# A change to a kernel

A Trainium2 kernel in raw Bass. Each change is traced through the code before it is run; then its result is given, and at the end why.

## The inputs

From the reference program:

~~~python
D_MODEL = 1024
BATCH = 1
SEQ = 512
DEPTH = 1
CHUNK = 64
D_MIX = D_MODEL
D_GMLP = D_MIX // 2
GMLP_GROUPS = 4
GMLP_GROUP_DIM = D_GMLP // GMLP_GROUPS
GMLP_BLOCK = 128
D_SB = D_MIX - D_GMLP
SB_HEADS = 8
SB_HEAD_DIM = D_SB // SB_HEADS
SB_QBLOCK = 128
N_EXPERTS = 64
TOP_K = 8
N_GROUPS = 8
TOPK_GROUPS = 4
D_EXPERT = D_MODEL // 4
D_SHARED = D_EXPERT
ROUTED_SCALE = 2.5
EPS = 1e-6
D_IN = 2 * D_GMLP + 3 * D_SB
kernel_name = 'hybrid_gmlp_stickbreak_moe_block'
_drawn_inputs = setup_inputs
def setup_inputs(seed: int = 0) -> dict:
    key = jax.random.key(seed)
    ks = jax.random.split(key, 24)
    n = lambda k, shape, s: jax.random.normal(k, shape, jnp.float32) * s
    L, D, E, F = DEPTH, D_MODEL, N_EXPERTS, D_EXPERT
    return {
        'x': n(ks[0], (BATCH, SEQ, D), 1.0),
        'c': n(ks[1], (BATCH, D), 1.0),
        'w_ada': n(ks[2], (L, D, 6 * D), 0.5 * D ** -0.5),
        'b_ada': n(ks[3], (L, 6 * D), 0.02),
        'g_pre_mix': 1.0 + n(ks[4], (L, D), 0.02),
        'w_in': n(ks[5], (L, D, D_IN), D ** -0.5),
        'ln_sgu_g': 1.0 + n(ks[6], (L, D_GMLP), 0.02),
        'ln_sgu_b': n(ks[7], (L, D_GMLP), 0.02),
        'w_spatial': n(ks[8], (L, GMLP_GROUPS, GMLP_BLOCK, GMLP_BLOCK), GMLP_BLOCK ** -0.5),
        'b_spatial': 1.0 + n(ks[9], (L, GMLP_GROUPS, GMLP_BLOCK), 0.1),
        'g_branch': 1.0 + n(ks[10], (L, D_MIX), 0.02),
        'w_out': n(ks[11], (L, D_MIX, D), D_MIX ** -0.5),
        'g_post_mix': 1.0 + n(ks[12], (L, D), 0.02),
        'g_pre_ffn': 1.0 + n(ks[13], (L, D), 0.02),
        'w_router': n(ks[14], (L, D, E), D ** -0.5),
        'router_bias': n(ks[15], (L, E), 0.01),
        'w_gate': n(ks[16], (L, E, D, F), D ** -0.5),
        'w_up': n(ks[17], (L, E, D, F), D ** -0.5),
        'w_down': n(ks[18], (L, E, F, D), F ** -0.5),
        'ws_gate': n(ks[19], (L, D, D_SHARED), D ** -0.5),
        'ws_up': n(ks[20], (L, D, D_SHARED), D ** -0.5),
        'ws_down': n(ks[21], (L, D_SHARED, D), D_SHARED ** -0.5),
        'g_post_ffn': 1.0 + n(ks[22], (L, D), 0.02),
    }
def setup_inputs(seed=0):
    import zlib
    import numpy as np
    out = dict(_drawn_inputs(seed))
    spreads = {}
    factors = {'g_pre_mix': 3.143,
     'ln_sgu_g': 6.824,
     'ln_sgu_b': 7.047,
     'g_branch': 4.027,
     'g_post_mix': 3.784,
     'g_post_ffn': 8.0}
    for name, (base, spread) in spreads.items():
        noise = np.random.default_rng([zlib.crc32(name.encode()), seed]).standard_normal(out[name].shape)
        drawn = base * np.exp(spread * noise) if base else spread * noise
        out[name] = __import__('jax').numpy.asarray(drawn.astype(out[name].dtype))
    for name, factor in factors.items():
        out[name] = (out[name] * factor).astype(out[name].dtype)
    return out
~~~

## The kernel

This version passes the check below. Parts that the changes do not touch are left out, as marked.

~~~python
from contextlib import ExitStack
import concourse.bass as bass
from concourse import mybir
F32 = mybir.dt.float32
F32R = mybir.dt.float32r
BF16 = mybir.dt.bfloat16
I32 = mybir.dt.int32
U32 = mybir.dt.uint32
ALU = mybir.AluOpType
ACT = mybir.ActivationFunctionType
AX_X = mybir.AxisListType.X
P = 128
D = 1024
T = 512
TT = T // P
KD = D // P
KH = KD // 2
WO_RING = 3
DG = 512
GROUPS = 4
HEADS = 8
HD = 64
CHUNK = 64
E = 64
TOPK = 8
EG = 8
EPG = E // EG
TOPG = 4
F = 256
KF = F // P
SCALE_ROUTED = 2.5
EPS = 1e-6
NEG = -1.0e30
CAP = 40.0
BANK = 512
OVER = TOPK * T // P
COLS = E + OVER + 2
VC = 6
BIG_ROW = 1 << 17
POOL_K = 2
def block_kernel(nc, x, c, w_ada, b_ada, g_pre_mix, w_in, ln_sgu_g, ln_sgu_b, w_spatial, b_spatial,
                 g_branch, w_out, g_post_mix, g_pre_ffn, w_router, router_bias, w_gate, w_up,
                 w_down, ws_gate, ws_up, ws_down, g_post_ffn, out):
    with ExitStack() as ctx:
        def sem(name):
            return ctx.enter_context(nc.semaphore(name))
        base = 16512
        def at(name, shape, dt, off):
            return nc.alloc_sbuf_tensor_at(name, shape, dt, offset=base + off)
        KB = 1024
# ... lines 51 to 53 left out
        yall = at("yall", [P, TT, 9, D], F32, 0)
# ... lines 55 to 89 left out
        hthi = at("hthi", [P, KD, P], F32R, 164 * KB)
# ... lines 91 to 107 left out
        def small(name, shape, dt):
            n = 1
            for s in shape[1:]:
                n *= s
            n *= 2 if dt == BF16 else 4
            t = at(name, shape, dt, smalls[0])
            smalls[0] += -(-n // 32) * 32
            return t
# ... lines 116 to 121 left out
        wspt = at("wspt", [P, GROUPS, P], F32, small0 + 3328)
# ... lines 123 to 179 left out
        ps = ctx.enter_context(nc.psum_tensor("ps", [P, 8 * BANK], F32))
        def bank(b, n=1):
            return ps[:, b * BANK:(b + n) * BANK]
        h_rows = nc.dram_tensor("h_rows", [T, D], F32, kind="Internal").ap()
        y_rows = nc.dram_tensor("y_rows", [9 * T, D], F32, kind="Internal").ap()
# ... lines 185 to 218 left out
        h1_dve = sem("h1_dve")
        wsp_tr = sem("wsp_tr")
        wsp_ok = sem("wsp_ok")
        proj_mm = sem("proj_mm")
        proj_ev = sem("proj_ev")
# ... lines 224 to 252 left out
        ssg_ok = sem("ssg_ok")
        sact_ok = sem("sact_ok")
        sat_tr = sem("sat_tr")
        sat_ev = sem("sat_ev")
# ... lines 257 to 278 left out
        gathered = sem("gathered")
        ht_tr = sem("ht_tr")
        hthi_ok = sem("hthi_ok")
        htlo_ok = sem("htlo_ok")
        gu_mm = sem("gu_mm")
        silu_ok = sem("silu_ok")
        act_ok = sem("act_ok")
        at_tr = sem("at_tr")
        acthi_ok = sem("acthi_ok")
        actlo_ok = sem("actlo_ok")
        dn_mm = sem("dn_mm")
        y_ok = sem("y_ok")
        idxs_ok = sem("idxs_ok")
        scattered = sem("scattered")
        v_loop = sem("v_loop")
        y_in = [sem(f"y_in{t}") for t in range(TT)]
        ysum_ok = sem("ysum_ok")
        out_ok = sem("out_ok")
        out_done = sem("out_done")
        ada_v = w_ada.rearrange("(p k) n -> p k n", k=KD)
        win_v = w_in.rearrange("(p k) n -> p k n", k=KD)
        wo_v = w_out.rearrange("(k p) n -> p k n", p=P)
        wg_v = w_gate.rearrange("e (p k) f -> e p (k f)", k=KD)
        wu_v = w_up.rearrange("e (p k) f -> e p (k f)", k=KD)
        wd_v = w_down.rearrange("e (p k) n -> e p (k n)", k=KF)
        y_v = y_rows.rearrange("(r t p) n -> t p r n", r=9, p=P)
        SC1, SH1, GA1, SC2, SH2, GA2 = 1, 0, 2, 4, 3, 5
        def ada_slot(n):
            slots = [m % 3 if m < 9 else m % 2 for m in range(n + 1)]
            same = [m for m in range(n + 1) if slots[m] == slots[n]]
            return slots[n], len(same), same[-2] if len(same) > 1 else None
        CHUNKS = [SC1, SH1, GA1, SC2, SH2, GA2]
        COLG = [DG, 0, 2 * DG, 2 * DG + 512, 2 * DG + 1024]
        PIECES = 2 * len(COLG)
        H1_BANK = [0, 1, 2, 3, 4, 5, 6, 4]
        H2_BANK = [6, 2, 0, 4]
        SH_BANK = [3, 0, 1, 3]
        ZOFF = {3: 0, 2: 512, 0: 896, 1: 1024}
        ZW = {t: P * (t + 1) for t in range(TT)}
        AOFF = {j: ZOFF[TT - 1 - j] for j in range(TT)}
        AW = {j: T - P * j for j in range(TT)}
        ST_X, ST_VS, ST_V, ST_G, ST_S, ST_O = range(6)
        def part(tile, slot, piece, c0, c1):
            if isinstance(slot, int):
                return tile[:, slot, piece, c0:c1]
            return tile[:, bass.ds(slot, 1), piece, c0:c1].rearrange("p s f -> p (s f)")
        def pair_out(ac, A, ct):
            ac.wait_ge(o_mm, 2 * ct + 2)
            if ct >= 1:
                ac.wait_ge(ss_mm, ct)
            A(sq[:, :], bank(6), ACT.Square)
            A(mixhi[1][:, ct, :], bank(6), ACT.Copy, scale=gb[:, 4 + ct:5 + ct]).then_inc(o_ev, 1)
        block = ctx.enter_context(nc.Block())
        @block.sync
        def _(sp):
# ... lines 334 to 357 left out
            def load_piece(e, slot, sems, p_):
                sp.dma_start(raw[:, slot, p_, :], (wg_v, wu_v, wd_v)[p_][bass.ds(e, 1)].rearrange("e p f -> p (e f)"))\
                  .then_inc(sems[p_], 16)
            def load(e, slot, sems, before):
                for p_ in range(3):
                    before(p_)
                    load_piece(e, slot, sems, p_)
            def freed(n):
                sp.wait_ge(lo_dve, n)
                sp.wait_ge(lo_pool, n)
# ... lines 368 to 388 left out
                    load(i * 2 + s, s, w_in_sem[s], lambda p_: freed(i * 6 + (3 * s - 5 + p_)))
            sp.wait_ge(over_ok, 1)
            n = sp.value_load(nover[0:1, 0:1], min_val=0, max_val=OVER)
            with sp.If(n > 0):
                with sp.Fori(0, n) as j:
                    e = sp.value_load(eid[0:1, bass.ds(j, 1)], min_val=0, max_val=E - 1)
                    load(e, 0, wx_in, lambda p_: freed(j * 3 + (3 * (E - 1) + 1 + p_)))
            sp.wait_ge(scattered, n * 16 + 16 * E)
            for t in range(TT):
                if t == 0:
                    sp.wait_ge(ysh_out[0], 16 * TT // 2)
                    sp.wait_ge(ysh_out[1], 16 * TT // 2)
                sp.dma_start(yall[:, t], y_v[t]).then_inc(y_in[t], 16)
            for t in range(TT):
                sp.wait_ge(out_ok, t + 1)
                sp.dma_start(out[t * P:(t + 1) * P, :], xs[:, t, :]).then_inc(out_done, 16)
            sp.wait_ge(out_done, 16 * TT)
        @block.gpsimd
        def _(gp):
            step = [0]
            def then(ins):
                step[0] += 1
                ins.then_inc(pool_step, 1)
                gp.wait_ge(pool_step, step[0])
            last_row, last_routed = gp.to_reg(T - 1), gp.to_reg(TOPK * T - 1)
            def pick(tile, op, fill, pattern, mult, base_=0):
                return gp.affine_select(out=tile, in_=tile, compare_op=op, fill=fill, base=base_,
                                        pattern=pattern, channel_multiplier=mult)
# ... lines 417 to 452 left out
            for j in range(2 * KD):
                gp.wait_ge(wohi_ok, j + 1)
                cols = slice((j % 2) * 512, (j % 2 + 1) * 512)
                gp.tensor_tensor(wolo[:, j // 2, cols], woraw[:, j % WO_RING], wohi[:, j // 2, cols].bitcast(F32),
                                 ALU.subtract).then_inc(wolo_ok, 1)
            gp.wait_ge(o_mm, HEADS)
            gp.wait_ge(a_ok, HEADS)
            gp.dma_start(wsgu[:, 0], ws_gate.rearrange("(p k) f -> p k f", k=KD)).then_inc(wsgu_in, 16)
            gp.dma_start(wsgu[:, 1], ws_up.rearrange("(p k) f -> p k f", k=KD)).then_inc(wsgu_in, 16)
# ... lines 462 to 472 left out
            def gather(b):
                gp.wait_ge(idx_ok, b + 1)
                gp.sem_inc(gather_go, 1)
                gp.indirect_dma_start(out=hg[:, :, :].rearrange("p k q -> p (k q)"), out_offset=None,
                                      in_=h_rows, in_offset=bass.IndirectOffsetOnAxis(ap=idxg[:, 0:1], axis=0),
                                      bounds_check=last_row, oob_is_err=False).then_inc(gathered, 16)
            def scatter(b):
                gp.wait_ge(y_ok, b + 1)
                gp.wait_ge(idxs_ok, b + 1)
                gp.sem_inc(scatter_go, 1)
                gp.indirect_dma_start(out=y_rows, out_offset=bass.IndirectOffsetOnAxis(ap=idxs[:, 0:1], axis=0),
                                      in_=ysb[:, :], in_offset=None,
                                      bounds_check=last_routed, oob_is_err=False).then_inc(scattered, 16)
            def low_raw(b, wslot, rslot, piece):
                gp.wait_ge(hi_ok, b * 3 + (piece + 1))
                c0 = 2048 - POOL_K * 256
                gp.tensor_tensor(part(wlo, wslot, piece, c0, 2048), raw[:, rslot, piece, c0:2048],
                                 part(whi, wslot, piece, c0, 2048).bitcast(F32), ALU.subtract)\
                  .then_inc(lo_pool, 1)
            def one(b, wslot, rslot, first):
                low_raw(b, wslot, rslot, 0)
                low_raw(b, wslot, rslot, 1)
                gather(b + 1)
                low_raw(b, wslot, rslot, 2)
                if first != 0 and first != 1:
                    scatter(b - 2)
# ... lines 499 to 521 left out
                    gp.tensor_copy(vtab[:, :, bass.ds(j + E, 1), :].rearrange("p t b v -> p t (b v)"),
                                   vtab[:, :, bass.ds(e, 1), :].rearrange("p t b v -> p t (b v)"))
            gp.sem_inc(fill_ok, 1)
            one(3, 1, 1, 2)
            with gp.Fori(2, E // 2) as i:
                for s in range(2):
                    one(i * 2 + s, s, s, 2)
            with gp.If(n > 0):
                with gp.Fori(E, n + E) as b:
                    one(b, b % 2, 0, 2)
            scatter(n + (E - 2))
            scatter(n + (E - 1))
        @block.scalar
        def _(ac):
            A = nc.scalar.activation
            step = [0]
            def then(ins):
                step[0] += 1
                ins.then_inc(a_step, 1)
                ac.wait_ge(a_step, step[0])
            def load(dst, src):
                ac.dma_start(dst, src).then_inc(vec_in, 16)
            def load_row(dst, src):
                ac.dma_start(dst, src).then_inc(row_in, 16)
            load(bsc[:, :], b_ada[SC1 * D:(SC1 + 1) * D].rearrange("(p k) -> p k", k=KD))
# ... lines 547 to 555 left out
            def take_root(st, c0=0, c1=TT):
                roots[0] += 1
                ac.wait_ge(var_ok, roots[0])
                A(root[:, st, c0:c1], var[:, st, c0:c1], ACT.Sqrt).then_inc(root_ok, 1)
# ... lines 560 to 565 left out
            for t in range(TT):
                A(z1[:, t].rearrange("p k q -> p q k"), xs[:, t, :].rearrange("p (q k) -> p q k", k=KD),
                  ACT.Copy, scale=rs[:, ST_X, t:t + 1]).then_inc(z_ok, 1)
            def piece_high(i):
                ac.wait_ge(win_in[i % 2], 16 * (i // 2 + 1))
                if i >= 2:
                    ac.wait_ge(proj_mm, 4 * (i - 1))
                A(wphi[:, i % 2], wraw[:, i % 2], ACT.Copy).then_inc(wphi_ok, 1)
            ac.wait_ge(ab_ok, 1)
            for k in range(KD):
# ... lines 576 to 582 left out
            def evacuate(g):
                for m in range(4):
# ... lines 585 to 590 left out
                    elif g == 2:
                        ins = A(qt[:, m, :], src, ACT.Copy, scale=HD ** -0.5)
                    elif g == 3:
                        ins = A(kt[:, m, :], src, ACT.Copy)
                    else:
                        ins = A(vv[:, m, :], src, ACT.Copy)
                    ins.then_inc(proj_ev, 1)
            def gated_out(k):
                ac.wait_ge(og_tr, k + 1)
                A(mixhi[0][:, k, :], bank(4 + k % 2), ACT.Copy, scale=gb[:, k:k + 1]).then_inc(og_ev, 1)
            piece_high(1)
            piece_high(2)
# ... lines 603 to 635 left out
            evacuate(4)
            for h in range(HEADS + 1):
                if h < HEADS:
                    ac.wait_ge(z_mm, h + 1)
                    if h >= 2:
# ... lines 641 to 643 left out
                if h >= 1:
                    g = h - 1
                    ac.wait_ge(att_tr, g + 1)
                    if g >= 2:
                        ac.wait_ge(o_mm, g - 1)
                    A(at_sb[:, g % 2, :], ps[:, 3 * BANK:3 * BANK + 1280], ACT.Copy).then_inc(a_ok, 1)
                if h < HEADS:
                    for n in (2 * h, 2 * h + 1):
                        ac.wait_ge(wo_in[n % WO_RING], 16 * (n // WO_RING + 1))
                        A(wohi[:, n // 2, (n % 2) * 512:(n % 2 + 1) * 512], woraw[:, n % WO_RING], ACT.Copy)\
                            .then_inc(wohi_ok, 1)
                if h >= 3 and h % 2 == 1:
# ... lines 656 to 658 left out
            def shared_silu(t):
                ac.wait_ge(sgu_mm, t + 1)
                if t >= 1:
                    ac.wait_ge(sact_ok, t)
                A(sg[:, :], bank(SH_BANK[t])[:, 0:F], ACT.Silu).then_inc(ssg_ok, 1)
            def shared_evac(t):
                ac.wait_ge(sat_tr, t + 1)
                if t >= 2:
                    ac.wait_ge(sdn_mm, t - 1)
                A(sht[:, t % 2], bank(6)[:, 0:F].rearrange("p (k q) -> p k q", k=KF), ACT.Copy)\
                    .then_inc(sat_ev, 1)
            def shared_rows(t):
                ac.wait_ge(sdn_mm, t + 1)
                if t >= 2:
                    ac.wait_ge(ysh_out[t % 2], 16)
                A(ysh[t % 2][:, :], bank(4, 2), ACT.Copy).then_inc(sdn_ev, 1)
            def high(b, wslot, rslot, piece, landed):
                ac.wait_ge(*landed)
                A(part(whi, wslot, piece, 0, 2048), raw[:, rslot, piece, :], ACT.Copy).then_inc(hi_ok, 1)
            def branch_g(t):
                ac.wait_ge(wo_mm, t + 1)
                if t == 0:
                    ac.wait_ge(rs_g_ok, 1)
                    ac.wait_ge(rs_sb_ok, 1)
                if t >= 2:
                    ac.wait_ge(h2_ok, t - 1)
                b0 = (t % 2) * 4
                A(o_sb[:, t % 2, :], bank(b0, 2), ACT.Copy, scale=rs[:, ST_G, t:t + 1]).then_inc(wo_a, 1)
            def squares_s(t):
                ac.wait_ge(wo_o, t + 1)
                A(junk[:, :], o_sb[:, t % 2, :], ACT.Square, accum_out=stat[:, ST_S, t:t + 1]).then_inc(sumsq, 1)
            def squares_o(t):
                ac.wait_ge(wo_x, t + 1)
                A(junk[:, :], xs[:, t, :], ACT.Square, accum_out=stat[:, ST_O, t:t + 1]).then_inc(sumsq, 1)
            def rows_out(t):
                ac.wait_ge(h2_tr, t + 1)
                A(h2t[:, :, t * P:(t + 1) * P], bank(H2_BANK[t], 2).rearrange("p (k q) -> p k q", k=KD), ACT.Copy)\
                    .then_inc(h2_ev, 1)
            for t in range(TT):
# ... lines 698 to 711 left out
            shared_silu(0)
            high(0, 0, 0, 0, (w_in_sem[0][0], 16))
            rows_out(TT - 1)
            ac.wait_ge(lg_mm, 1)
            A(scores[:, :, :], ps[:, 2 * BANK:2 * BANK + TT * E].rearrange("p (t e) -> p t e", t=TT),
              ACT.Sigmoid).then_inc(sig_ok, 1)
            high(0, 0, 0, 1, (w_in_sem[0][1], 16))
            shared_evac(0)
            shared_silu(1)
            shared_rows(0)
            shared_evac(1)
            high(0, 0, 0, 2, (w_in_sem[0][2], 16))
            shared_silu(2)
            shared_rows(1)
            shared_evac(2)
            shared_silu(3)
            shared_rows(2)
            shared_evac(3)
            ac.wait_ge(ht_tr, 1)
            A(hthi[:, :, :], bank(0, 2).rearrange("p (k q) -> p k q", k=KD), ACT.Copy).then_inc(hthi_ok, 1)
            shared_rows(3)
            def silu(b):
                ac.wait_ge(gu_mm, b + 1)
                A(sg[:, :], bank(2)[:, 0:F], ACT.Silu).then_inc(silu_ok, 1)
            def ht_high(b):
                ac.wait_ge(ht_tr, b + 1)
                A(hthi[:, :, :], bank(0, 2).rearrange("p (k q) -> p k q", k=KD), ACT.Copy).then_inc(hthi_ok, 1)
            def y_out(b):
                ac.wait_ge(scattered, b * 16)
                A(ysb[:, :], bank(4, 2), ACT.Copy).then_inc(y_ok, 1)
            def one(b, wslot, rslot, landed, first):
                high(b, wslot, rslot, 0, landed[0])
                high(b, wslot, rslot, 1, landed[1])
                if first == 1:
                    ac.wait_ge(gu_mm, b)
                    A(sg[:, :], bank(2)[:, 0:F], ACT.Silu).then_inc(silu_ok, 1)
                else:
                    silu(b - 1)
                ht_high(b)
                if first >= 2:
                    ac.wait_ge(dn_mm, b - 1)
                high(b, wslot, rslot, 2, landed[2])
                if first == 2:
                    A(ysb[:, :], bank(4, 2), ACT.Copy).then_inc(y_ok, 1)
                if first > 2:
                    y_out(b - 2)
# ... lines 758 to 775 left out
            for t in range(TT):
                ac.wait_ge(ysum_ok, t + 1)
                A(junk[:, :], yall[:, t, 0, :], ACT.Square, accum_out=stat[:, ST_S, t:t + 1]).then_inc(sumsq, 1)
                take_root(ST_S, t, t + 1)
        @block.tensor
        def _(pe):
            mm = pe.matmul
            def transpose(o, i):
                return pe.transpose(o, i, ident[:, :])
            pe.wait_ge(const_ok, 1)
            pe.wait_ge(z_ok, TT)
            def h1_transposes(k):
                for t in range(TT):
                    ins = transpose(bank(H1_BANK[k])[:, t * P:(t + 1) * P], z1[:, t, k, :])
                ins.then_inc(h1_tr, 1)
# ... lines 791 to 801 left out
            def modulation_row(ch):
                pe.wait_ge(acc_ok, ch + 1)
                if ch > 2:
                    pe.wait_ge(row_ok, ch - 2)
                for hf in range(2):
                    ins = mm(bank(6 + hf), ones[:, :], acc[:, ch % 2, hf * 512:(hf + 1) * 512],
                             start=True, stop=True)
                ins.then_inc(mod_mm, 1)
# ... lines 810 to 829 left out
            def mix(g):
                if g >= 2:
                    pe.wait_ge(og_ok, g - 1)
                mm(bank(4 + g % 2), wspt[:, g, :], v_sb[:, :, g * P:(g + 1) * P], start=True, stop=True)\
                    .then_inc(mixed_mm, 1)
            def gated_tr(k):
                if k >= 2:
                    pe.wait_ge(og_lo, k - 1)
                for t in range(TT):
                    ins = transpose(bank(4 + k % 2)[:, t * P:(t + 1) * P], u_sb[:, t, k * P:(k + 1) * P])
                ins.then_inc(og_tr, 1)
# ... lines 841 to 843 left out
            pe.wait_ge(vec_in, 16 * 6)
            for g in range(GROUPS):
                ins = transpose(bank(4)[:, g * P:(g + 1) * P], wsp[:, g, :])
            ins.then_inc(wsp_tr, 1)
            project(2)
            project(3)
# ... lines 850 to 852 left out
            modulation_row(3)
            pe.wait_ge(wsp_ok, 1)
            pe.wait_ge(vn_ok, 1)
            mix(0)
# ... lines 857 to 861 left out
            modulation_row(4)
            pe.wait_ge(og_ok, GROUPS)
            gated_tr(0)
            gated_tr(1)
# ... lines 866 to 873 left out
            def scores_mm(h):
                r0, ct = HD * (h % 2), h // 2
                if h >= 1:
                    pe.wait_ge(beta_ok, 2 * h)
                for t in (3, 2, 0, 1):
                    mm(ps[:, ZOFF[t]:ZOFF[t] + ZW[t]], qt[r0:r0 + HD, ct, t * P:(t + 1) * P],
                       kt[r0:r0 + HD, ct, 0:ZW[t]], start=(t != 0), stop=True, skip_group_check=True)
                for t in (3, 2, 0, 1):
                    o = ZOFF[t] + P * t
                    ins = mm(ps[:, o:o + P], identb[:, :], negmask[:, :], start=False, stop=True,
                             skip_group_check=True)
                ins.then_inc(z_mm, 1)
            def weights_tr(h):
                pe.wait_ge(att_ok, h + 1)
                if h >= 1:
                    pe.wait_ge(a_ok, h)
                for t in range(TT):
                    for j in range(t + 1):
                        o = 3 * BANK + AOFF[j] + P * (t - j)
                        i = ZOFF[t] + P * j
                        ins = transpose(ps[:, o:o + P], beta[:, h % 2, i:i + P])
                ins.then_inc(att_tr, 1)
            def values_mm(h):
                r0, ct = HD * (h % 2), h // 2
                pe.wait_ge(a_ok, h + 1)
                if h % 2 == 0 and h >= 2:
                    pe.wait_ge(o_lo, ct)
                for j in range(TT):
                    ins = mm(bank(6)[r0:r0 + HD, j * P:T], vv[:, j, h * HD:(h + 1) * HD],
                             at_sb[:, h % 2, AOFF[j]:AOFF[j] + AW[j]], start=(j == 0), stop=(j == TT - 1),
                             skip_group_check=True)
                ins.then_inc(o_mm, 1)
            def squares_mm(ct):
                pe.wait_ge(o_ev, ct + 1)
                for t in range(TT):
                    ins = mm(ps[:, 7 * BANK + 4 * t + ct:7 * BANK + 4 * t + ct + 1], sq[:, t * P:(t + 1) * P],
                             ones[:, 0:1], start=True, stop=True)
                ins.then_inc(ss_mm, 1)
            for h in range(HEADS + 2):
                if h < HEADS:
                    scores_mm(h)
                if h >= 2:
                    values_mm(h - 2)
                if 1 <= h <= HEADS:
                    weights_tr(h - 1)
                if h >= 4 and h % 2 == 0:
                    squares_mm((h - 4) // 2)
            squares_mm(3)
            def out_proj(t):
                b0 = (t % 2) * 4
                if t == 0:
                    pe.wait_ge(wolo_ok, 2 * KD)
                    pe.wait_ge(o_lo, 4)
                if t == 1:
                    pe.wait_ge(rs_sb_ok, 1)
                if t >= 2:
                    pe.wait_ge(wo_o, t - 1)
# ... lines 931 to 940 left out
            def h2_transposes(t):
                pe.wait_ge(h2_ok, t + 1)
                pe.wait_ge(wo_o, (2, 3, 3, 4)[t])
                for k in range(KD):
                    ins = transpose(ps[:, H2_BANK[t] * BANK + k * P:H2_BANK[t] * BANK + (k + 1) * P],
                                    h2p[:, t % 2, k, :])
                ins.then_inc(h2_tr, 1)
            def router(t):
                pe.wait_ge(h2_ev, t + 1)
                for k in range(KD):
                    ins = mm(ps[:, 2 * BANK + t * E:2 * BANK + (t + 1) * E], h2t[:, k, t * P:(t + 1) * P],
                             wr[:, k, :], start=(k == 0), stop=(k == KD - 1))
                if t == TT - 1:
                    ins.then_inc(lg_mm, 1)
            def shared_up(t):
                if t == 3:
                    pe.wait_ge(sact_ok, 1)
                for k in range(KD):
                    ins = mm(bank(SH_BANK[t]), h2t[:, k, t * P:(t + 1) * P], wsgu[:, :, k, :],
                             start=(k == 0), stop=(k == KD - 1))
                ins.then_inc(sgu_mm, 1)
            def shared_tr(t):
                pe.wait_ge(sact_ok, t + 1)
                if t == 0:
                    pe.wait_ge(h2_ok, TT)
                for k in range(KF):
                    ins = transpose(bank(6)[:, k * P:(k + 1) * P], act_s[:, k, :])
                ins.then_inc(sat_tr, 1)
            def shared_down(t):
                pe.wait_ge(sat_ev, t + 1)
                if t >= 1:
                    pe.wait_ge(sdn_ev, t)
                for hf in range(2):
                    for k in range(KF):
                        ins = mm(bank(4 + hf), sht[:, t % 2, k, :], wsd[:, k, hf * 512:(hf + 1) * 512],
                                 start=(k == 0), stop=(k == KF - 1))
                ins.then_inc(sdn_mm, 1)
            def positions():
                pe.wait_ge(sel_ok, 1)
                for t in range(TT):
                    for t2 in range(t + 1):
                        ins = mm(ps[:, 7 * BANK + t * E:7 * BANK + (t + 1) * E], (ustrb if t2 == t else onesb)[:, :],
                                 selb[:, t2, :], start=(t2 == 0), stop=(t2 == t))
                ins.then_inc(cnt_mm, 1)
            def indices(b):
                pe.wait_ge(onehot_ok, b + 1)
                for t in range(TT):
                    ins = mm(ps[:, 7 * BANK:7 * BANK + VC], s_onehot[:, t, :], vcur[:, t, :],
                             start=(t == 0), stop=(t == TT - 1))
                ins.then_inc(idx_mm, 1)
            def rows_in(b):
                pe.wait_ge(gathered, b * 16 + 16)
                for k in range(KD):
                    ins = transpose(ps[:, k * P:(k + 1) * P], hg[:, k, :])
                ins.then_inc(ht_tr, 1)
            def wpart(tile, slot, lo, n_, k):
                if n_ == 2:
                    v = tile[:, slot, 0:2, k * F:(k + 1) * F] if isinstance(slot, int) else \
                        tile[:, bass.ds(slot, 1), 0:2, k * F:(k + 1) * F].rearrange("p s g f -> p (s g) f")
                    return v
                return part(tile, slot, 2, k * 512, (k + 1) * 512)
            def gate_up(b, slot):
                pe.wait_ge(lo_dve, b * 3 + 2)
                pe.wait_ge(lo_pool, b * 3 + 2)
                pe.wait_ge(htlo_ok, b + 1)
                for k in range(KD):
                    hi, lo = wpart(whi, slot, 0, 2, k), wpart(wlo, slot, 0, 2, k)
                    mm(bank(2), hthi[:, k, :], hi, start=(k == 0), stop=False)
                    mm(bank(2), hthi[:, k, :], lo, start=False, stop=False)
                    ins = mm(bank(2), htlo[:, k, :], hi, start=False, stop=(k == KD - 1))
                ins.then_inc(gu_mm, 1)
# ... lines 1012 to 1024 left out
            def acts_tr(b):
                pe.wait_ge(act_ok, b + 1)
                for k in range(KF):
                    ins = transpose(ps[:, 3 * BANK + k * P:3 * BANK + (k + 1) * P], act_s[:, k, :])
                ins.then_inc(at_tr, 1)
            def one(b, slot, prev, first):
                gate_up(b, slot)
                rows_in(b + 1)
                if first >= 1:
                    down(b - 1, prev, first == 1)
                indices(b + 2)
                acts_tr(b)
            out_proj(0)
# ... lines 1038 to 1044 left out
            pe.wait_ge(wsgu_in, 32)
            shared_up(0)
            pe.wait_ge(wr_in, 16)
            router(0)
            router(1)
            router(2)
            h2_transposes(3)
            router(3)
            shared_tr(0)
            shared_up(1)
            pe.wait_ge(wsd_in, 16)
            shared_down(0)
            shared_tr(1)
            shared_up(2)
            positions()
            shared_down(1)
            shared_tr(2)
            indices(0)
            shared_up(3)
            indices(1)
            shared_down(2)
            shared_tr(3)
            rows_in(0)
            shared_down(3)
            for t in range(TT):
                ins = mm(ps[0:E, 6 * BANK:6 * BANK + 1], selb[:, t, :], onesb[:, 0:1],
                         start=(t == 0), stop=(t == TT - 1))
            ins.then_inc(count_mm, 1)
            one(0, 0, 1, 0)
            pe.wait_ge(ext_ok, 1)
            mm(ps[0:E, 6 * BANK + 1:6 * BANK + 2], ustrb[0:E, 0:E], extb[:, :], start=True, stop=True)
            mm(ps[0:1, 6 * BANK + 2:6 * BANK + 3], extb[:, :], onesb[0:E, 0:1], start=True, stop=True)\
                .then_inc(start_mm, 1)
            one(1, 1, 0, 1)
            pe.wait_ge(selx_ok, 1)
# ... lines 1080 to 1092 left out
        def _(v):
            V = nc.vector
            step = [0]
            def then(ins):
                step[0] += 1
                ins.then_inc(v_step, 1)
                v.wait_ge(v_step, step[0])
            sums = [0]
            vars_ = [0]
            def factor(st, width, c0=0, c1=TT, src=None, wait=True):
                if wait:
                    sums[0] += 1
                    v.wait_ge(sumsq, sums[0])
                vv_, rr, r = var[:, st, c0:c1], root[:, st, c0:c1], rs[:, st, c0:c1]
                V.tensor_scalar(vv_, stat[:, st, c0:c1] if src is None else src, 1.0 / width, EPS,
                                ALU.mult, ALU.add).then_inc(var_ok, 1)
                vars_[0] += 1
                v.wait_ge(root_ok, vars_[0])
                then(V.reciprocal(r, rr))
                then(V.tensor_tensor(nt[:, c0:c1], r, r, ALU.mult))
                then(V.tensor_tensor(nt[:, c0:c1], nt[:, c0:c1], vv_, ALU.mult))
                then(V.tensor_scalar(nt[:, c0:c1], nt[:, c0:c1], -0.5, 1.5, ALU.mult, ALU.add))
                then(V.tensor_tensor(r, r, nt[:, c0:c1], ALU.mult))
            v.wait_ge(sc_ok, 1)
            def weigh_piece(n):
                ch, q = n // 4, n % 4
                if q == 0 and ch >= 2:
                    v.wait_ge(mod_mm, ch - 1)
                slot, count, _ = ada_slot(n)
                v.wait_ge(ada_in[slot], 16 * count)
                for r in range(2):
                    k = 2 * q + r
                    src = ada[slot][:, r, :]
                    if k == 0:
                        ins = V.tensor_scalar(acc[:, ch % 2, :], src, sc_col[:, 0:1], None, ALU.mult)
                    else:
                        ins = V.scalar_tensor_tensor(out=acc[:, ch % 2, :], in0=src, scalar=sc_col[:, k:k + 1],
                                                     in1=acc[:, ch % 2, :], op0=ALU.mult, op1=ALU.add)
                    if r == 0:
                        then(ins)
                    else:
                        ins.then_inc(ada_used, 1)
                        v.wait_ge(ada_used, n + 1)
                if q == 3:
                    v.sem_inc(acc_ok, 1)
            def low_out(br, k, src):
                return V.scalar_tensor_tensor(out=mixlo[br][:, k, :], in0=src,
                                              scalar=gb[:, 4 * br + k:4 * br + k + 1],
                                              in1=mixhi[br][:, k, :].bitcast(F32), op0=ALU.mult, op1=ALU.subtract)
            def gated_low(k):
                v.wait_ge(og_ev, k + 1)
                low_out(0, k, bank(4 + k % 2)).then_inc(og_lo, 1)
            for n in range(8):
                weigh_piece(n)
                if n == 2:
                    factor(ST_X, D)
# ... lines 1149 to 1157 left out
            def piece_low(i):
                v.wait_ge(wphi_ok, i + 1)
                V.tensor_tensor(wplo[:, i % 2, 0:KH // 2], wraw[:, i % 2, 0:KH // 2],
                                wphi[:, i % 2, 0:KH // 2].bitcast(F32), ALU.subtract).then_inc(wplo_dve, 1)
# ... lines 1162 to 1168 left out
            def mod_row(ch, dst, gain, plus_one):
                v.wait_ge(mod_mm, ch + 1)
                if plus_one:
                    ins = V.scalar_tensor_tensor(out=dst[:, :], in0=bank(6, 2), scalar=1.0, in1=dst[:, :],
                                                 op0=ALU.add, op1=ALU.add)
                else:
                    ins = V.tensor_tensor(dst[:, :], bank(6, 2), dst[:, :], ALU.add)
                if gain:
                    then(ins)
                    v.wait_ge(grow_in, 16 * gain)
                    ins = V.tensor_tensor(dst[:, :], dst[:, :], grow[:, :], ALU.mult)
                ins.then_inc(row_ok, 1)
            def gate(g):
                v.wait_ge(mixed_mm, g + 1)
                V.scalar_tensor_tensor(out=u_sb[:, :, g * P:(g + 1) * P],
                                       in0=bank(4 + g % 2).rearrange("p (t q) -> p t q", t=TT),
                                       scalar=bsp[:, g:g + 1], in1=u_sb[:, :, g * P:(g + 1) * P],
                                       op0=ALU.add, op1=ALU.mult).then_inc(og_ok, 1)
            piece_low(1)
            for i in range(2, PIECES):
# ... lines 1189 to 1200 left out
                        ins = V.tensor_scalar(v_sb[:, t, :], v_sb[:, t, :], nt[:, t:t + 1], None, ALU.add)
                    ins.then_inc(vmean_ok, 1)
                if i == 7:
                    gate(0)
                    gate(1)
                if i == 8:
                    gate(2)
                    gate(3)
                if i == 9:
                    gated_low(0)
                    gated_low(1)
                piece_low(i)
                weigh_piece(2 * i + 4)
                weigh_piece(2 * i + 5)
                if i == 3:
                    v.wait_ge(wsp_tr, 1)
                    then(V.tensor_copy(wspt[:, :, :], bank(4).rearrange("p (g q) -> p g q", g=GROUPS)))
                    V.memset(wspt[CHUNK:P, :, 0:CHUNK], 0.0).then_inc(wsp_ok, 1)
                if i == 4:
                    factor(ST_V, DG)
                    for t in range(TT):
                        then(V.scalar_tensor_tensor(out=v_sb[:, t, :], in0=v_sb[:, t, :],
                                                    scalar=rs[:, ST_V, t:t + 1], in1=lng[:, :],
                                                    op0=ALU.mult, op1=ALU.mult))
                        ins = V.tensor_tensor(v_sb[:, t, :], v_sb[:, t, :], lnb[:, :], ALU.add)
                        ins.then_inc(vn_ok, 1) if t == TT - 1 else then(ins)
            gated_low(2)
            gated_low(3)
            mod_row(5, ga2, 3, False)
            factor(ST_G, DG)
            v.sem_inc(rs_g_ok, 1)
            def pair_low(ct):
                v.wait_ge(o_ev, ct + 1)
                low_out(1, ct, bank(6)).then_inc(o_lo, 1)
            v.wait_ge(restart_ok, 1)
            for h in range(HEADS):
                v.wait_ge(beta_ok, 2 * h + 2)
                then(V.tensor_tensor_scan(rest[:, h % 2, ::-1], rest[:, h % 2, ::-1], restart[:, ::-1], 1.0,
                                          ALU.mult, ALU.max))
# ... lines 1240 to 1249 left out
            def project_out(t):
                v.wait_ge(wo_a, t + 1)
                o = o_sb[:, t % 2, :]
                V.scalar_tensor_tensor(out=o, in0=bank((t % 2) * 4 + 2, 2), scalar=rs[:, ST_X, t:t + 1], in1=o,
                                       op0=ALU.mult, op1=ALU.add).then_inc(wo_o, 1)
            def residual(t):
                o = o_sb[:, t % 2, :]
                factor(ST_S, D, t, t + 1)
                then(V.scalar_tensor_tensor(out=o, in0=o, scalar=rs[:, ST_S, t:t + 1], in1=ga1[:, :],
                                            op0=ALU.mult, op1=ALU.mult))
                V.tensor_tensor(xs[:, t, :], xs[:, t, :], o, ALU.add).then_inc(wo_x, 1)
            def second_norm(t):
                o = o_sb[:, t % 2, :]
                factor(ST_O, D, t, t + 1)
                then(V.scalar_tensor_tensor(out=o, in0=xs[:, t, :], scalar=rs[:, ST_O, t:t + 1], in1=a2[:, :],
                                            op0=ALU.mult, op1=ALU.mult))
                if t >= 2:
                    v.wait_ge(h2_out[t % 2], 16)
                    v.wait_ge(h2_tr, t - 1)
                V.tensor_tensor(h2p[:, t % 2].rearrange("p k q -> p q k"),
                                o.rearrange("p (q k) -> p q k", k=KD),
                                b2[:, :].rearrange("p (q k) -> p q k", k=KD), ALU.add).then_inc(h2_ok, 1)
# ... lines 1272 to 1278 left out
            second_norm(TT - 1)
            def shared_act(t):
                v.wait_ge(ssg_ok, t + 1)
                if t >= 1:
                    v.wait_ge(sat_tr, t)
                V.tensor_tensor(act_s[:, :, :].rearrange("p k q -> p q k"),
                                bank(SH_BANK[t])[:, F:2 * F].rearrange("p (q k) -> p q k", k=KF),
                                sg[:, :].rearrange("p (q k) -> p q k", k=KF), ALU.mult).then_inc(sact_ok, 1)
            v.sem_inc(lo_dve, 3)
            shared_act(0)
            v.wait_ge(sig_ok, 1)
            then(V.tensor_tensor(biased[:, :, :], scores[:, :, :],
# ... lines 1291 to 1309 left out
            then(V.tensor_scalar(gm[:, :, :], gm[:, :, :], float(TOPG), None, ALU.is_lt))
            shared_act(1)
            gmb = gm[:, :, :].unsqueeze(3).to_broadcast([P, TT, EG, EPG])
            then(V.tensor_tensor(masked[:, :, :].rearrange("p t (g e) -> p t g e", g=EG),
# ... lines 1314 to 1348 left out
            def over_count():
                v.wait_ge(count_mm, 1)
                cnt = ps[0:E, 6 * BANK:6 * BANK + 1]
                then(V.tensor_scalar(ext[:, 0:1], cnt, 128.5, None, ALU.is_gt))
                for lim in (256.5, 384.5):
                    then(V.scalar_tensor_tensor(out=ext[:, 0:1], in0=cnt, scalar=lim, in1=ext[:, 0:1],
                                                op0=ALU.is_gt, op1=ALU.add))
                V.tensor_copy(extb[:, :], ext[:, 0:1]).then_inc(ext_ok, 1)
# ... lines 1357 to 1367 left out
            def over_tables():
                v.wait_ge(over_mm, 1)
                V.tensor_copy(offs[:, :], ps[:, 6 * BANK + 128:6 * BANK + 128 + OVER])
                V.tensor_copy(eid[:, :], ps[0:1, 6 * BANK + 64:6 * BANK + 64 + OVER]).then_inc(over_ok, 1)
            PER = 6
            def col(tile, b, *rest):
                if isinstance(b, int):
                    return tile[:, b:b + 1]
                return tile[:, bass.ds(b, 1)]
            def onehot(b):
                src = vtab[:, :, b, :] if isinstance(b, int) else \
                    vtab[:, :, bass.ds(b, 1), :].rearrange("p t b v -> p t (b v)")
                V.tensor_copy(vcur[:, :, :], src)
                for t in range(TT):
                    pcol = posb[:, t, b:b + 1] if isinstance(b, int) else posb[:, t, bass.ds(b, 1)]
                    ins = V.tensor_scalar(s_onehot[:, t, :], iotab[:, :], pcol, None, ALU.is_equal)
                ins.then_inc(onehot_ok, 1)
            def tables(b):
                v.wait_ge(idx_mm, b + 1)
                k = [0]
                def chained(ins):
                    k[0] += 1
                    ins.then_inc(v_loop, 1)
                    v.wait_ge(v_loop, b * PER + k[0])
                chained(V.tensor_reduce(pair[:, :], ps[:, 7 * BANK:7 * BANK + VC].rearrange("p (a c) -> p a c", a=2),
                                        AX_X, ALU.add))
                chained(V.tensor_scalar(inval[:, :], pair[:, 0:1], 0.0, float(BIG_ROW), ALU.is_equal, ALU.mult))
                chained(V.scalar_tensor_tensor(out=desti[:, :], in0=pair[:, 0:1], scalar=-1.0, in1=inval[:, :],
                                               op0=ALU.add, op1=ALU.add))
                chained(V.tensor_copy(col(gater, b), pair[:, 1:2]))
                chained(V.tensor_copy(col(destr, b), desti[:, :]))
                chained(V.tensor_scalar(idxg[:, :], desti[:, :], (BIG_ROW >> 1) | (T - 1), None, ALU.bitwise_and))
                assert k[0] == PER
                v.sem_inc(idx_ok, 1)
            def low(b, wslot, rslot, piece):
                v.wait_ge(hi_ok, b * 3 + (piece + 1))
                c1 = 2048 - POOL_K * 256
                V.tensor_tensor(part(wlo, wslot, piece, 0, c1), raw[:, rslot, piece, 0:c1],
                                part(whi, wslot, piece, 0, c1).bitcast(F32), ALU.subtract).then_inc(lo_dve, 1)
            def times_up(b):
                v.wait_ge(silu_ok, b + 1)
                V.scalar_tensor_tensor(out=act_s[:, :, :].rearrange("p k q -> p q k"),
                                       in0=sg[:, :].rearrange("p (q k) -> p q k", k=KF), scalar=col(gater, b),
                                       in1=bank(2)[:, F:2 * F].rearrange("p (q k) -> p q k", k=KF),
                                       op0=ALU.mult, op1=ALU.mult).then_inc(act_ok, 1)
            def ht_low(b):
                v.wait_ge(hthi_ok, b + 1)
                V.tensor_tensor(htlo[:, :, :], bank(0, 2).rearrange("p (k q) -> p k q", k=KD),
                                hthi[:, :, :].bitcast(F32), ALU.subtract).then_inc(htlo_ok, 1)
            def acts_split(b):
                v.wait_ge(at_tr, b + 1)
                src = bank(3)[:, 0:F].rearrange("p (k q) -> p k q", k=KF)
                V.tensor_copy(acthi[:, :, :], src).then_inc(acthi_ok, 1)
                v.wait_ge(acthi_ok, b + 1)
                V.tensor_tensor(actlo[:, :, :], src, acthi[:, :, :].bitcast(F32), ALU.subtract).then_inc(actlo_ok, 1)
            def rows_of(b):
                if not (isinstance(b, int) and b == 0):
                    v.wait_ge(scattered, b * 16)
                V.tensor_copy(idxs[:, :], col(destr, b)).then_inc(idxs_ok, 1)
            def one(b, wslot, rslot, first):
                if first >= 1:
                    low(b, wslot, rslot, 0)
                    low(b, wslot, rslot, 1)
                    times_up(b - 1)
                ht_low(b)
                tables(b + 1)
                onehot(b + 2)
                if first >= 1:
                    low(b, wslot, rslot, 2)
                    acts_split(b - 1)
                if first >= 2:
                    rows_of(b - 2)
            onehot(0)
            for s in range(2):
                v.wait_ge(h2_out[s], 16 * TT // 2)
            shared_act(2)
            tables(0)
            onehot(1)
            shared_act(3)
            one(0, 0, 0, 0)
            over_count()
            one(1, 1, 1, 1)
            over_select()
            one(2, 0, 0, 2)
            over_tables()
            one(3, 1, 1, 2)
            v.wait_ge(fill_ok, 1)
            with v.Fori(2, E // 2) as i:
                for s in range(2):
                    one(i * 2 + s, s, s, 2)
            n = v.value_load(nover[0:1, 0:1], min_val=0, max_val=OVER)
            with v.If(n > 0):
                with v.Fori(E, n + E) as b:
                    one(b, b % 2, 0, 2)
            times_up(n + (E - 1))
            acts_split(n + (E - 1))
            rows_of(n + (E - 2))
            rows_of(n + (E - 1))
            for t in range(TT):
                v.wait_ge(y_in[t], 16)
                for r in range(1, 9):
                    ins = V.tensor_tensor(yall[:, t, 0, :], yall[:, t, 0, :], yall[:, t, r, :], ALU.add)
                    ins.then_inc(ysum_ok, 1) if r == 8 else then(ins)
                factor(ST_S, D, t, t + 1)
                then(V.scalar_tensor_tensor(out=yall[:, t, 0, :], in0=yall[:, t, 0, :], scalar=rs[:, ST_S, t:t + 1],
                                            in1=ga2[:, :], op0=ALU.mult, op1=ALU.mult))
                V.tensor_tensor(xs[:, t, :], xs[:, t, :], yall[:, t, 0, :], ALU.add).then_inc(out_ok, 1)
_INS = ['x', 'c', 'w_ada', 'b_ada', 'g_pre_mix', 'w_in', 'ln_sgu_g', 'ln_sgu_b', 'w_spatial', 'b_spatial',
        'g_branch', 'w_out', 'g_post_mix', 'g_pre_ffn', 'w_router', 'router_bias', 'w_gate', 'w_up',
        'w_down', 'ws_gate', 'ws_up', 'ws_down', 'g_post_ffn']
def kernel(**inputs):
    import numpy as _np
    import concourse.bacc as _bacc
# ... lines 1481 to 1484 left out
    for name in _INS:
# ... lines 1486 to 1488 left out
        args.append(nc.dram_tensor(f"in_{name}_dram", a.shape, _mybir.dt.from_np(a.dtype),
                                   kind="ExternalInput").ap())
    args.append(nc.dram_tensor("out_0_dram", (T, D), _mybir.dt.float32, kind="ExternalOutput").ap())
# ... lines 1492 to 1495 left out
~~~

## The check

Each version is built for the chip and then run in the instruction-level simulator with its race detector on. The run must end, and the outputs must be finite and agree with the reference within bounds. A version can fail by a data race, a semaphore race, a deadlock, NaN or inf, wrong values, a read of memory that it has not written, or a refusal by the build. The simulator fills memory that was never written with NaN and refuses most reads of bytes that still belong to an earlier tile. The race detector takes semaphore waits and drains, with what follows from them, as order. Queue order serves between TensorE's matmuls and transposes, except in the row-tile case below; on another engine it does not order a compute instruction's write after an earlier compute instruction's read, whatever the distance. It also counts as data races, when nothing orders them, two engines on one PSUM bank and 32-partition quadrant, reads included; two matmuls from different row tiles of one tiling mode into one bank and quadrant; and two Pool instructions in which different Q7 cores both read or both write the same 16 partitions, the cores being counted from each operand's start partition. A wait on an engine's compute instruction covers its earlier compute instructions. Most reads of SBUF or PSUM bytes last written under another tensor's name are refused, padding included.

## Change 1, to the kernel above

~~~diff
--- before.py
+++ after.py
@@ -291,7 +291,8 @@
         idxs_ok = sem("idxs_ok")
         scattered = sem("scattered")
         v_loop = sem("v_loop")
-        y_in = [sem(f"y_in{t}") for t in range(TT)]
+        y_in = [sem(f"y_in{t}_{g}") for t in range(TT) for g in range(3)]
+        ypool_ok = sem("ypool_ok")
         ysum_ok = sem("ysum_ok")
         out_ok = sem("out_ok")
         out_done = sem("out_done")
@@ -398,7 +399,8 @@
                 if t == 0:
                     sp.wait_ge(ysh_out[0], 16 * TT // 2)
                     sp.wait_ge(ysh_out[1], 16 * TT // 2)
-                sp.dma_start(yall[:, t], y_v[t]).then_inc(y_in[t], 16)
+                for g in range(3):
+                    sp.dma_start(yall[:, t, 3 * g:3 * g + 3], y_v[t][:, 3 * g:3 * g + 3]).then_inc(y_in[3 * t + g], 16)
             for t in range(TT):
                 sp.wait_ge(out_ok, t + 1)
                 sp.dma_start(out[t * P:(t + 1) * P, :], xs[:, t, :]).then_inc(out_done, 16)
@@ -531,6 +533,10 @@
                     one(b, b % 2, 0, 2)
             scatter(n + (E - 2))
             scatter(n + (E - 1))
+            for t in range(TT):
+                gp.wait_ge(y_in[3 * t + 1], 16)
+                then(gp.tensor_tensor(yall[:, t, 3], yall[:, t, 3], yall[:, t, 4], ALU.add))
+                gp.tensor_tensor(yall[:, t, 3], yall[:, t, 3], yall[:, t, 5], ALU.add).then_inc(ypool_ok, 1)
         @block.scalar
         def _(ac):
             A = nc.scalar.activation
@@ -721,14 +727,14 @@
             shared_rows(0)
             shared_evac(1)
             high(0, 0, 0, 2, (w_in_sem[0][2], 16))
+            shared_rows(1)
             shared_silu(2)
-            shared_rows(1)
+            ac.wait_ge(ht_tr, 1)
+            A(hthi[:, :, :], bank(0, 2).rearrange("p (k q) -> p k q", k=KD), ACT.Copy).then_inc(hthi_ok, 1)
             shared_evac(2)
             shared_silu(3)
             shared_rows(2)
             shared_evac(3)
-            ac.wait_ge(ht_tr, 1)
-            A(hthi[:, :, :], bank(0, 2).rearrange("p (k q) -> p k q", k=KD), ACT.Copy).then_inc(hthi_ok, 1)
             shared_rows(3)
             def silu(b):
                 ac.wait_ge(gu_mm, b + 1)
@@ -912,10 +918,10 @@
             for h in range(HEADS + 2):
                 if h < HEADS:
                     scores_mm(h)
+                if 1 <= h <= HEADS:
+                    weights_tr(h - 1)
                 if h >= 2:
                     values_mm(h - 2)
-                if 1 <= h <= HEADS:
-                    weights_tr(h - 1)
                 if h >= 4 and h % 2 == 0:
                     squares_mm((h - 4) // 2)
             squares_mm(3)
@@ -1055,16 +1061,16 @@
             pe.wait_ge(wsd_in, 16)
             shared_down(0)
             shared_tr(1)
-            shared_up(2)
             positions()
             shared_down(1)
+            indices(0)
+            shared_up(2)
+            indices(1)
+            rows_in(0)
             shared_tr(2)
-            indices(0)
             shared_up(3)
-            indices(1)
             shared_down(2)
             shared_tr(3)
-            rows_in(0)
             shared_down(3)
             for t in range(TT):
                 ins = mm(ps[0:E, 6 * BANK:6 * BANK + 1], selb[:, t, :], onesb[:, 0:1],
@@ -1210,12 +1216,6 @@
                     gated_low(0)
                     gated_low(1)
                 piece_low(i)
-                weigh_piece(2 * i + 4)
-                weigh_piece(2 * i + 5)
-                if i == 3:
-                    v.wait_ge(wsp_tr, 1)
-                    then(V.tensor_copy(wspt[:, :, :], bank(4).rearrange("p (g q) -> p g q", g=GROUPS)))
-                    V.memset(wspt[CHUNK:P, :, 0:CHUNK], 0.0).then_inc(wsp_ok, 1)
                 if i == 4:
                     factor(ST_V, DG)
                     for t in range(TT):
@@ -1224,6 +1224,12 @@
                                                     op0=ALU.mult, op1=ALU.mult))
                         ins = V.tensor_tensor(v_sb[:, t, :], v_sb[:, t, :], lnb[:, :], ALU.add)
                         ins.then_inc(vn_ok, 1) if t == TT - 1 else then(ins)
+                weigh_piece(2 * i + 4)
+                weigh_piece(2 * i + 5)
+                if i == 3:
+                    v.wait_ge(wsp_tr, 1)
+                    then(V.tensor_copy(wspt[:, :, :], bank(4).rearrange("p (g q) -> p g q", g=GROUPS)))
+                    V.memset(wspt[CHUNK:P, :, 0:CHUNK], 0.0).then_inc(wsp_ok, 1)
             gated_low(2)
             gated_low(3)
             mod_row(5, ga2, 3, False)
@@ -1440,9 +1446,9 @@
             onehot(0)
             for s in range(2):
                 v.wait_ge(h2_out[s], 16 * TT // 2)
-            shared_act(2)
             tables(0)
             onehot(1)
+            shared_act(2)
             shared_act(3)
             one(0, 0, 0, 0)
             over_count()
@@ -1464,8 +1470,13 @@
             rows_of(n + (E - 2))
             rows_of(n + (E - 1))
             for t in range(TT):
-                v.wait_ge(y_in[t], 16)
-                for r in range(1, 9):
+                for r in (1, 2, 3, 6, 7, 8):
+                    if r == 1:
+                        v.wait_ge(y_in[3 * t], 16)
+                    if r == 3:
+                        v.wait_ge(ypool_ok, t + 1)
+                    if r == 6:
+                        v.wait_ge(y_in[3 * t + 2], 16)
                     ins = V.tensor_tensor(yall[:, t, 0, :], yall[:, t, 0, :], yall[:, t, r, :], ALU.add)
                     ins.then_inc(ysum_ok, 1) if r == 8 else then(ins)
                 factor(ST_S, D, t, t + 1)
~~~

### Trace

1. Hunks in order.
 - Semaphores: `y_in` goes from 4 to 12, index 3t+g, and `ypool_ok` is new.
 - SP: the load of `yall[:, t]` becomes three DMAs of three rows each, one semaphore apiece.
 - Pool: after the last scatters, per t, `yall[:, t, 3]` gains rows 4 and 5.
 - Scalar: `shared_rows(1)` moves before `shared_silu(2)`. The first `hthi` copy (banks 0 and 1) moves before `shared_evac(2)`.
 - TensorE heads: `weights_tr(h - 1)` (banks 3 to 5) goes before `values_mm(h - 2)` (bank 6).
 - TensorE shared section: `positions`, `indices(0)`, `indices(1)` (bank 7), `rows_in(0)` (banks 0 and 1) and `shared_up(2)` (bank 1) are reordered against `shared_tr(2)`.
 - Vector (two hunks): the `i == 4` normalisation goes before `weigh_piece(2 * i + 4)`, and the `wspt` block stays after them.
 - Vector: `tables(0)` and `onehot(1)` go before `shared_act(2)`.
 - Vector tail: the row sum is 1, 2, 3, 6, 7, 8 with three waits.

2. Tail loads. For t=0 the DMAs write rows 0-2, 3-5 and 6-8 on `y_in[0]`, `[1]`, `[2]`; for t=3 on 9, 10, 11. `y_v[t]` has dims p, r, n, so `[:, 3 * g:3 * g + 3]` selects r, matching the three-row destination. Every semaphore receives exactly one 16, and each wait is for 16, so an intermediate count cannot pass. The overwrite of earlier tiles is still behind `sp.wait_ge(scattered, n * 16 + 16 * E)`, in front of all of them.

3. Pool adds. Are the operands legal and ordered? They are F32 in SBUF, which Pool may access. The first add waits `y_in[3 * t + 1]`, and `then` makes the second wait for its completion through `pool_step`, so the accumulated row 3 is read after it is written. The second increments `ypool_ok`; Vector waits t+1 before r=3. The Vector engine touches rows 0, 1, 2 meanwhile, disjoint from 3, 4, 5. The `step` count is taken outside the runtime loops here. The sum 0+1+2+(3+4+5)+6+7+8 names all nine rows, with row 0's final add on `ysum_ok`. Only the rounding order differs.

4. Heads loop. Could the swap close a cycle? At h=3 TensorE issues scores 3, weights 2, values 1. `weights_tr(2)` waits `att_ok` 3 and `a_ok` 2. `a_ok` 2 is Scalar's copy of g=1, which needs no `o_mm`. Scalar's copy of g=2 waits `att_tr` 3 and `o_mm` 1; values 0 were issued at h=2. At h=8, weights 7 waits `a_ok` 7 (g=6, needing `o_mm` 5, values 4 from h=6). At h=4, `values_mm(2)` waits `o_lo` 1, fed by `pair_out(0)` after `o_mm` 2, and values 1 were issued at h=3. Slot `at_sb[:, g % 2]` is still protected by `o_mm` g-1, and banks 3 to 5 by `a_ok` h. The swap introduces no cycle among the printed waits.

5. Vector `i == 4`. The normalisation waits for sums and a root, and now precedes pieces 12 and 13. `acc_ok` 4 comes only with piece 15, at i=5, so no `acc_ok` is withheld. The lines that load ada and w_in are left out, and no finding rests on them. For i=3 the order of pieces 10 and 11 against `wspt` is as before.

6. Shared section: does it still advance? TensorE now runs down 0, tr 1, positions, down 1, indices 0, up 2, indices 1, rows_in 0, tr 2, up 3, down 2, tr 3, down 3. Scalar `shared_rows(1)` needs `sdn_mm` 2, which down 1 gives before up 2; then `shared_silu(2)` needs `sgu_mm` 3 from up 2. Vector's `tables(0)` needs `idx_mm` 1 from indices 0, and its `onehot(1)` gives `onehot_ok` 2 to indices 1. `tables(0)` gives `idx_ok` 1, which lets the first gather through. Scalar's `hthi` copy then waits `ht_tr` 1 from rows_in 0. No cycle shows.

7. Who still uses banks 0 and 1 when `rows_in(0)` writes? It executes `transpose(ps[:, k * P:(k + 1) * P], hg[:, k, :])` for k=0..7, columns 0 to 1023, hence bank 0 for k=0..3 and bank 1 for k=4..7, all partitions.
 - Bank 0 held `shared_up(1)`. `shared_tr(1)` waits `sact_ok` 2 earlier on TensorE, so its silu and its product are finished. That half closes.
 - Bank 1: `SH_BANK[2]` is 1. `shared_up(2)` writes all 512 columns there, immediately before indices 1 and rows_in 0. Its readers are Scalar's `A(sg[:, :], bank(SH_BANK[t])[:, 0:F], ACT.Silu)` and Vector's `bank(SH_BANK[t])[:, F:2 * F]` in `shared_act(2)`.

8. Does any wait order those readers before `rows_in(0)`? Its own wait is `pe.wait_ge(gathered, b * 16 + 16)`, i.e. 16. The gather's printed gate is `idx_ok` 1, posted by `tables(0)`, now ahead of `shared_act(2)` on Vector. `indices(1)` waits `onehot_ok` 2, posted by `onehot(1)`, also ahead of `shared_act(2)`. The last `sact_ok` count TensorE has awaited is 2. The wait for 3 sits in `shared_tr(2)`, now after the transposes. In the old order both `shared_tr(2)` and `shared_tr(3)` came first, giving `sact_ok` 4. Scalar's silu 2 waits only for `sgu_mm` 3, and TensorE awaits no `ssg_ok`. The indirect route through `sat_ev` or `sdn_ev` gives at most `sat_ev` 2 and `sdn_ev` 1, both before silu 2 on Scalar.

9. Could the gather's latency provide the order? It makes the readers likely to be early, but of the engines' compute a DMA completion orders only what preceded its issue through waits or drains. The issue of the first gather is left out; the printed body of `gather` has no wait on either reader. With F=256, silu covers columns 0-255 of bank 1 and the product 256-511; transposes k=4..7 cover both, the same bank, quadrants and bytes. The Trainium skill's PSUM page says that a TensorE write and a Scalar or Vector read of one bank and quadrant must be kept apart by semaphores. This is an unordered write after read against both engines. If the transposes were early, `shared_act(2)` would also multiply gathered rows instead of the up product, but the missing order stands before any value does.

10. Remaining place: `shared_up(3)` writes bank 3 after `sact_ok` 1, and `shared_tr(2)` has already waited `sact_ok` 3. The moved `hthi` copy reads banks 0 and 1 after `ht_tr` 1. `indices(1)` rewrites bank 7 after `onehot(1)`, which follows the reduction completed in `tables(0)` through `v_loop`. These close.

11. Weighing: the tail split and the head swap hold. The fault is `rows_in(0)` overwriting bank 1 without order against `shared_silu(2)` and `shared_act(2)`. It does not depend on a cycle or a particular value, and comes long before the tail. The forecast is a data race on PSUM bank 1, with wrong values only as a lesser alternative.

Verdict before the run: it fails with a data race (chance of passing: 4 in 100).

### Result

The version failed with a data race.

~~~text
PsumBankConflict: PSUM bank conflict (core 0): Activation READ(ps) and the earlier PE WRITE(ps) both use PSUM bank 1, partitions 0-31, and nothing orders them: the earlier instruction is PE instruction #1070 and engine Activation is only synchronized with PE instructions through #1058.
Prior Instruction I-2599 :  PE Matmult out=[dt.float32@ps_set+896:[[4096, 128], [1, 128]]] in=[dt.float32@ident_113_set:[[128, 128], [1, 128]], dt.float32@hg_89_set+896:[[1024, 128], [1, 128]]] start_tensor_calc=True stop_tensor_calc=True is_transpose=True tile_size=(128, 128) tile_position=(0, 0)  update:S[ht_tr]++1
Current Instruction I-1189 : ACT Activation wait:S[sact_ok]>=2 out=[dt.float32@sg_120_set:[[256, 128], [1, 256]]] in=[dt.float32@ps_set+512:[[4096, 128], [1, 256]], 0, 1, 0] func=ActivationFunctionType.Silu  update:S[ssg_ok]++1
~~~

## Trying a fix

Steps 7 and 8 found this fault. PE #1070, the `ht_tr` transpose at `ps_set+896`, ends `rows_in(0)`; the silu at `ps_set+512` is `shared_silu(2)`. Activation knows PE only through #1058. Awaiting `sact_ok` 3 before `rows_in(0)` orders both bank-1 readers.

~~~diff
--- before.py
+++ after.py
@@ -1067,4 +1067,5 @@
             shared_up(2)
             indices(1)
+            pe.wait_ge(sact_ok, 3)
             rows_in(0)
             shared_tr(2)
~~~

`shared_act(2)` follows `shared_silu(2)` through `ssg_ok` 3, so its `sact_ok` count covers both readers. It needs `sgu_mm` 3 and `sat_tr` 2, both issued before the new wait, and `idx_mm` 1 and `onehot_ok` 2 come first without TensorE's later work. The fourth increment follows the third on Vector, so the count is sound. The remaining risk is the earlier `hthi` write, since left-out placements could overlap live data, and the unrun tail. Chance of passing: 87 in 100.

The patched version passed the check.

The patched version passed, so the wait closes the reported race and no second fault stood behind it in this check; it was not run on a chip. The patch cures the fault. It gives up some overlap: transposes k=0 to 3 write only bank 0, yet wait too. A wait between k=3 and k=4 would spare them.

## Why change 1 failed

The rule is in the check: two engines on one PSUM bank and quadrant need order. Before the change, `shared_tr(2)` and `shared_tr(3)` stood ahead of `rows_in(0)`, and their `sact_ok` 3 and 4 covered both readers. The Trainium skill's PSUM page says such an overlap raises a collision error and gives wrong reads. A chip is therefore exposed whenever timing makes them overlap or reverse (not run).

The trace in hindsight. The forecast was right, and steps 7 and 8 decided it. Step 8 has one false statement: "Scalar's silu 2 waits only for `sgu_mm` 3". `shared_silu(t)` also waits `sact_ok` t for t >= 1. That wait does not order the reader against the later transposes, so the finding stands. Step 1 is wrong to say that `positions` and `shared_up(2)` are reordered against `shared_tr(2)`: both stood before it already, and only `indices(0)`, `indices(1)` and `rows_in(0)` crossed it. Step 9 expected the readers to be early, but in the run the silu read came after the transpose. The result settles step 9's doubt: the hidden issue of the first gather supplied no order. The message does not name `shared_act(2)`, but it follows the silu through `ssg_ok` 3, so an order after it would have covered the silu as well; it was unordered too. The passing run of the patched version agrees with steps 2, 3 and 4, that the tail split and the head swap hold. Step 3's remark on `step` and step 5 rest partly on left-out lines.

To carry over. When TensorE work that writes a PSUM bank is moved earlier, list the last Scalar and Vector accesses, reads and writes, to the quadrants of that bank which it writes, and check that a TensorE wait before the write covers each of them, directly or through another engine's waits. One wait may cover several. Here a wait in a neighbouring helper, `shared_tr(2)`, had guarded bank 1 and was left behind it.
